# A change to a kernel

A Trainium2 kernel in raw Bass. Each change is traced through the code before it is run; then its result is given, and at the end why.

## The inputs

From the reference program:

~~~python
D_MODEL = 1024
BATCH = 1
SEQ = 256
DEPTH = 1
CHUNK = 64
N_MEM = 256
EPS = 1e-6
SB_HEADS = 8
SB_HEAD_DIM = 64
SB_WIDTH = SB_HEADS * SB_HEAD_DIM
SB_Q_BLOCK = 128
GDN_HEADS = 4
GDN_HEAD_DIM = 128
GDN_WIDTH = GDN_HEADS * GDN_HEAD_DIM
CONV_WIDTH = 4
X_HEADS = 4
X_HEAD_DIM = D_MODEL // X_HEADS
PEER_HEADS = 8
PEER_KEYS = 128
PEER_EXPERTS = PEER_KEYS * PEER_KEYS
PEER_TOPK = 16
PEER_QDIM = 256
PEER_TOKEN_BLOCK = 128
IN_SPLIT_SIZES = (SB_WIDTH, SB_WIDTH, SB_WIDTH, GDN_WIDTH, GDN_WIDTH, GDN_WIDTH, GDN_WIDTH,
                  GDN_HEADS, GDN_HEADS, D_MODEL, D_MODEL)
IN_COLS = 3 * SB_WIDTH + 4 * GDN_WIDTH + 2 * GDN_HEADS + 2 * D_MODEL
GLA_HEADS = 4
GLA_DK = 128
GLA_DV = 128
GLA_LOWRANK = 16
GLA_TAU = 16.0
GLA_QK = GLA_HEADS * GLA_DK
GLA_V = GLA_HEADS * GLA_DV
SGU_GROUPS = 4
SGU_GROUP_DIM = 128
SGU_BLOCK = 128
SGU_W = SGU_GROUPS * SGU_GROUP_DIM
PEER_DKEY = 256
PEER_NKEYS = 128
PEER_EXPERTS_2 = PEER_NKEYS * PEER_NKEYS
def setup_inputs(seed=0):
    out = dict(first_inputs(seed))
    for name, value in second_inputs(seed + 1).items():
        if name != "x":
            out[name + "_2"] = value
    return out
def setup_inputs(seed=0):
    import zlib
    import numpy as np
    out = dict(_drawn_inputs(seed))
    spreads = {}
    factors = {'g_cross': 3.327,
     'g_mem': 2.79,
     'gla_norm_g_2': 67.424,
     'sgu_ln_g_2': 154.462,
     'sgu_ln_b_2': 156.218,
     'sgu_b_2': 74.261,
     'g_peer': 3.065,
     'norm2_g_2': 21.175}
    for name, (base, spread) in spreads.items():
        noise = np.random.default_rng([zlib.crc32(name.encode()), seed]).standard_normal(out[name].shape)
        drawn = base * np.exp(spread * noise) if base else spread * noise
        out[name] = __import__('jax').numpy.asarray(drawn.astype(out[name].dtype))
    for name, factor in factors.items():
        out[name] = (out[name] * factor).astype(out[name].dtype)
    return out
~~~

## The kernel

This version passes the check below. Parts that the changes do not touch are left out, as marked.

~~~python
import numpy as np
import concourse.bass as bass
from concourse import mybir
from contextlib import ExitStack
F32 = mybir.dt.float32
F32R = mybir.dt.float32r
U32 = mybir.dt.uint32
ALU = mybir.AluOpType
ACT = mybir.ActivationFunctionType
AX = mybir.AxisListType
D = 1024
WR = 4
UR = 8
FD = 640
RAW_COLS = 512
# ... lines 16 to 21 stand in the diff
NEG = -1e30
# ... lines 23 to 56 left out
        self.handle, self.by, self.count, self.values = handle, by, 0, {}
    def up(self, *step):
        self.count += self.by
        self.values[step] = self.count
        return self.handle, self.by
    def at(self, *step):
        return self.handle, self.values.get(step, 1) if Signal.counting else self.values[step]
    def now(self):
        return self.handle, self.count
class Ring:
# ... lines 67 to 78 left out
    def index(self, use):
        return (self.turn.get(use, 0) if Signal.counting else self.turn[use]) % len(self.places)
# ... lines 81 to 96 left out
    def wait_ge(self, *a):
        return self
    def then_inc(self, *a):
        return self
    def matmul(self, *a, **k):
        return self
# ... lines 103 to 114 left out
T_GATHER = {1: (351, 1.75), 2: (1268, 2.0)}
# ... lines 116 to 122 stand in the diff
LATER = 91
def dense_beat(l, c):
    return T_DENSE[l][0] + T_DENSE[l][1] * c
def dense_act(l, n):
    return dense_beat(l, 4 * n + 3) + 1
def gate_out(l, t, j):
    return T_GATE[l, t][0] + T_GATE[l, t][1] * (j + 1) + 1.4
# ... lines 130 to 146 left out
    return FIRST_SCORE[j] if (l, t) == (1, 0) else sel_beat(l, t, j) + (-4 if j else 5)
# ... lines 148 to 153 stand in the diff
        sb = lambda name, shape, dt=F32: ctx.enter_context(nc.sbuf_tensor(name, shape, dt))
# ... lines 155 to 159 left out
        VH, VL = sb("v_hi", [128, 2, D - RAW_COLS], F32R), sb("v_lo", [128, 2, D - RAW_COLS], F32R)
        SPARE = sb("spare_sb", [128, 4 * RAW_COLS])
        AB0 = sb("ab_sb", [128, 1024])
        BIG = sb("big_sb", [128, 32768])
        WSH, WSL = sb("wsm_hi", [128, 128], F32R), sb("wsm_lo", [128, 128], F32R)
        CST = sb("cst_sb", [128, C_END * 128])
        VEC = sb("vec_sb", [128, V_END])
        X = sb("x_sb", [128, 2, D])
        NT = sb("nt_sb", [128, 4096])
# ... lines 169 to 173 left out
        ROW = sb("row_sb", [128, D])
        SUB = sb("sub_sb", [128, 2, 256])
        SM = sb("sm_sb", [128, 420])
        with ExitStack() as early:
            GL = early.enter_context(nc.sbuf_tensor("g_lo", [128, 2, 256], F32R))
# ... lines 179 to 182 left out
        H = sb("h_sb", [128, 128])
        with ExitStack() as early:
            GH = early.enter_context(nc.sbuf_tensor("g_hi", [128, 2, 256], F32R))
        EF = sb("ef_sb", [128, 2, 2, 128])
        NP = ctx.enter_context(nc.psum_tensor("bank_n", [128, 1024], F32))
        banks = [NP[:, 0:512], NP[:, 512:1024]] + [ctx.enter_context(nc.psum_tensor(f"bank{i}", [128, 512], F32)) for i in range(2, 8)]
# ... lines 189 to 239 left out
        GM = BIG[:, :].rearrange("p (b c t) -> p b c t", b=2, c=128)
        UB = [BIG[:, i * D:(i + 1) * D] for i in range(UR)]
# ... lines 242 to 248 left out
        TN = [tb3, ta3]
# ... lines 250 to 257 stand in the diff
        LSL = [NT[:, 0:FD], CST[:, C_US * 128:C_US * 128 + FD], CST[:, C_US * 128 + FD:C_US * 128 + 2 * FD]] + [
            SPARE[:, i * FD:(i + 1) * FD] for i in range(3)]
        sums = [[banks[0], banks[1]], [banks[4], banks[5]]]
        total = [sums[0][0][:, 0:D - FD], [sums[1][0][:, :], sums[1][1][:, :]]]
# ... lines 262 to 276 left out
        x_in, mem_in, w_in, kq_in, mq_in, tq_in, sub_in, u_in, ut_in, v_in, low_in, out_in = slots = [
            [landing(f"{n}{i}") for i in range(k)] for n, k in (
                ("x_in", 2), ("mem_in", 2), ("w_in", WR), ("kq_in", 4), ("mq_in", 4), ("tq_in", 4), ("sub_in", 6), ("u_in", UR), ("ut_in", DR), ("v_in", 6), ("low_in", 6), ("out", 2))]
        ring_a, ring_b, ring_c, ring_m = Ring(banks[2:4]), Ring(banks[4:6]), Ring(banks[6:8]), Ring(banks[0:2])
# ... lines 281 to 307 left out
        pooled = lambda k: k % POOLDOT == 1
        def sync_program(e):
# ... lines 310 to 334 left out
            def weights():
# ... lines 336 to 338 left out
                def up(t, half_, beats):
                    for n in range(2):
                        yield beats[n]
                        chunk(("up", 1, t, half_, n), UP[1, half_] + n, (mix_p, "up", 1, t, half_, n))
# ... lines 343 to 387 left out
                    yield from query(1, h, b)
# ... lines 389 to 395 stand in the diff
                    chunk(("in2", n), 58 + n, (split_v, "lo", ("in2", n)))
                def up(t, h, n):
                    chunk(("up", 2, t, h, n), UP[2, h] + n, (mix_p, "up", 2, t, h, n))
# ... lines 399 to 432 left out
            def rows():
                yield 119.5
# ... lines 435 to 444 stand in the diff
                e.dma_start(WLR, a["wlr"]).then_inc(*wlr_in.up("all"))
                e.dma_start(SGB, a["sgub"]).then_inc(*sgub_in.up("all"))
                yield 1077
                e.wait_ge(*sel_p.at("s", 1, 1, 3))
                e.dma_start(SUB[:, 0, :], a["subk2"]).then_inc(*subk2_in.up("all"))
                yield 1136
# ... lines 451 to 457 stand in the diff
                    n = subkey_place(t, h)
# ... lines 459 to 465 left out
                e.wait_ge(*proj_p.at("mm", ("mv", 3)))
                for h in range(2, 6):
                    load(0, h)
                for t, h, b in ((0, 6, FIRST_SEL[0] + 12), (1, 4, T_SEL[1, 1][0] + 10)):
                    yield b
                    e.wait_ge(*sel_p.at("s", 1, t, 0))
                    load(t, h)
                    load(t, h + 1)
            def dense(l):
                for c in range(128):
                    yield dense_beat(l, c - DR) + 0.2 if c >= DR else (352, 1250)[l - 1]
                    if c == 0:
                        e.wait_ge(*proj_p.at("mm", ("mv", 3) if l == 1 else ("in2", 15)))
                    if c >= DR:
                        e.wait_ge(*dense_p.at("c", l, c - DR))
# ... lines 481 to 490 stand in the diff
                        if s - 6 < 128 - TAIL:
                            e.wait_ge(*val_v.at("vl", l, s - 6))
                        e.wait_ge(*val_p.at("whole", l, s - 6))
                    lo_ = FD if ts == (0,) else 0
# ... lines 495 to 501 stand in the diff
                                    X[:, t, h * 512:(h + 1) * 512]).then_inc(*out_in[t].up(h))
            in_turn(first(), weights(), weights2(), rows(), subkeys(), dense(1), values(1), dense(2), values(2), store())
            for t in range(2):
                e.wait_ge(*out_in[t].at(1))
        def tensor_program(e):
# ... lines 507 to 587 left out
            def gdn(t):
# ... lines 589 to 720 left out
            def row(what, l, ring, place, beat):
                yield beat
                for h in range(2):
                    bk = take(ring, ("row", what, l, h), (row_a, what, l, h))
                    if h == 0:
                        e.wait_ge(*row_in.at(what, l))
                    e.matmul(bk[:, :], cm(C_UI)[0:1, :], place[0:1, h * 512:(h + 1) * 512], start=True, stop=True).then_inc(*row_p.up(what, l, h))
# ... lines 728 to 805 left out
            def mixer1(t):
                if t == 0:
                    yield from up(1, 0, 0, OSB[0], (169.4, 172.8), [stick_a.at("out", 0, 1)])
                    yield from up(1, 0, 1, OG[0], (176.2, 179.6), [gdn_v.at(0, "og")])
                    yield from square(("sq", 1), 0, 213, mix_v.at("mg", 1, 0, 1))
                else:
                    yield from up(1, 1, 0, OSB[1], (288, 291.4), [stick_a.at("out", 1, 1)])
                    yield from up(1, 1, 1, OG[1], (295, 298.4), [gdn_v.at(1, "og")])
                    yield from square(("sq", 1), 1, 302, mix_v.at("mg", 1, 1, 1))
                yield from cross(t)
            def mixer2(t):
                s = 46 * t
                yield from up(2, t, 0, Y2[t][:, 0:512], (1201 + s, 1204.4 + s), [gla_v.at(t, "ya")])
                yield from up(2, t, 1, Y2[t][:, 512:1024], (1208 + s, 1211.5 + s), [sgu_v.at(t, "yb")])
                yield from square(("sq", 2), t, 1217 + s, mix_v.at("mg", 2, t, 1))
            def peer_norm(l, t):
                b = {(1, 0): 294, (1, 1): 292 + LATER, (2, 0): 1234, (2, 1): 1280}[l, t]
                yield from transposed(ring_a, ("peer", l), t, N[:, t, :], (b, b + 0.8), "n3", norm_a)
            def queries(l, t):
# ... lines 825 to 838 left out
            def scores(l, t):
# ... lines 840 to 852 left out
            def experts(l, t):
                yield T_GATE[l, 1][0] - 5 if t else T_GATE[l, t][0] - 6
                bk = take(ring_c, ("et", l, t), (gate_v, "eq", l, 1, 31) if t else (gate_a, "et", l, 0))
                e.wait_ge(*sel_v.at("er", l, t, 3))
                for w in range(2):
                    i = e.transpose(hs(bk, w), EF[:, t, w, :], ident)
                i.then_inc(*gate_p.up("et", l, t))
            def dense(l):
                for c in range(128):
                    yield dense_beat(l, c)
                    if c % 4 == 0:
                        bk = take(ring_b, ("h", l, c // 4), (dense_a, "h", l, c // 4))
                        if c == 0:
                            e.wait_ge(*norm_a.at("tab", "peer", l, 1, 1))
                    e.wait_ge(*ut_in[c % DR].at(l, c))
                    for k in range(8):
                        i = e.matmul(hs(bk, c % 4), UT[:, c % DR, k * 128:(k + 1) * 128], TN[1][:, k, :], start=k == 0, stop=k == 7)
                    i.then_inc(*dense_p.up("c", l, c))
            def gates(l, t):
# ... lines 872 to 877 left out
                else:
                    e.wait_ge(*dot_v.at("mu", l, 7))
                e.transpose(bk[:, 0:128], GATE[:, 1, :] if t else H[:, :], ident).then_inc(*gate_p.up("at", l, t))
                for j in range(32):
                    yield T + dt * j + 2
                    place = ab[j % len(ab)]
                    bk = take(ring_a, ("gm", l, t, j), (gate_v if t and groups_before(l, j) else gate_a, "gm", l, t, j))
                    e.wait_ge(*gate_a.at("sc", l, t, j))
                    for n in range(4):
# ... lines 887 to 895 stand in the diff
                        for x in range(2):
                            take(ring_b, ("sums", l, x), (fin_v, "fin", l, 1, 1))
                    yield T_VAL[l][0] + T_VAL[l][1] * s - 0.5
                    e.wait_ge(*v_in[vslot(s)].at(l, s))
                    if s == 0:
                        e.wait_ge(*gate_a.at("gm", l, 1, 31))
# ... lines 902 to 913 stand in the diff
                        if part == 0:
                            e.wait_ge(*val_a.at("gh", l, s))
                        else:
                            e.wait_ge(*val_v.at(("", "gl", "vl")[part], l, s))
                        for w, t in enumerate(ts):
                            i = e.matmul(total[1][1] if t else total[0], x[:, w, :], y[:, b, (0 if t else FD - RAW_COLS):],
                                         start=part == 0 and s == 0, stop=False)
                        if part:
                            i.then_inc(*val_p.up(f"p{part}", l, s))
# ... lines 923 to 1001 left out
            def sgu(t):
                yield (1129, 1196)[t]
                bk = take(ring_c, ("sgu", t), (sgu_v, t, "yb"))
# ... lines 1005 to 1008 left out
                for g in range(4):
                    e.matmul(hs(bk, g), hs(XC, g), hs(SWT, g), start=True, stop=False)
# ... lines 1011 to 1021 stand in the diff
# ... lines 1022 to 1024 left out
            def squares(step, src, beats, ready):
                for h in range(2):
                    yield beats[h]
                    for r in ready[h]:
                        e.wait_ge(*r)
                    if h == 0 and norm_a.count:
                        e.wait_ge(*norm_a.now())
                    act(half(JUNK, h), half(src, h), ACT.Square, accum_out=small(1, "sq", *step, h)).then_inc(*norm_a.up("sq", *step, h))
# ... lines 1033 to 1044 left out
            def norm_mem():
                for t in range(2):
                    yield from squares(("mem", t), MN[:, t, :], (22 + t, 22.3 + t), [[mem_in[t].at("mem")], []])
            def split_one(use, beat):
                yield beat
                (wh, wl), free = (ring_s2 if second(use) else ring_s).take(use, (proj_p, "mm", use))
                for f in free:
                    e.wait_ge(*f)
# ... lines 1053 to 1061 stand in the diff
                e.wait_ge(*wsm_in.at("all"))
# ... lines 1063 to 1147 left out
            def gdn(t):
# ... lines 1149 to 1250 left out
            def row(what, l, place, beat):
                yield beat
                for h in range(2):
                    e.wait_ge(*row_p.at(what, l, h))
                    copy(half(place, h), ring_c.place(("row", what, l, h))[:, :]).then_inc(*row_a.up(what, l, h))
            def mixer1(t):
# ... lines 1257 to 1286 left out
            def peer_norm(l, t):
# ... lines 1288 to 1300 left out
            def queries(l, t):
                for j in range(4):
                    yield turned_beat(l, t, j)
                    e.wait_ge(*sel_p.at("q", l, t, 2 * j + 1))
                    if j or t:
                        e.wait_ge(*sel_p.at("s", l, *((t, j - 1) if j else (0, 3))))
                    elif l == 2:
                        e.wait_ge(*sgu_p.at(1))
                    copy(SW[:, 0:512], ring_c.place(("q", l, t, j))[:, :]).then_inc(*sel_a.up("qt", l, t, j))
            def softmax(l, t):
                for j in range(4):
                    yield sel_beat(l, t, j) + 23
                    F = SV[:, j % 2, :]
                    e.wait_ge(*sel_v.at("nb", l, t, j))
                    for h in range(2):
                        act(GATE[:, t, j * 32 + h * 16:j * 32 + (h + 1) * 16], F[:, 192 + 16 * h:208 + 16 * h], ACT.Exp,
                            bias=F[:, 224 + h:225 + h], accum_out=F[:, 226 + h:227 + h]).then_inc(*sel_a.up("ge", l, t, j, h))
            def experts(l):
# ... lines 1319 to 1330 left out
            def dense(l):
# ... lines 1332 to 1349 left out
            def gates(l, t):
# ... lines 1351 to 1359 left out
                e.wait_ge(*gate_a.now())
                def place_out(j):
                    done = groups_before(l, j) if t else 0
                    part = lying(l, done)[1]
                    if j == 0:
                        e.wait_ge(*sel_p.at("q", l, 1, 7))
                    if done < 32:
                        e.wait_ge(*gate_p.at("mm", l, t, j))
                        copy(GM[:, t, part, 4 * j:4 * j + 4], by_chunk(ring_a.place(("gm", l, t, j))[:, :])[:, part, :]).then_inc(*gate_a.up("gm", l, t, j))
                for j in range(32):
                    yield T + dt * j + 1
                    place = ab[j % len(ab)]
                    e.wait_ge(*gate_v.at("eq", l, t, j))
                    for n in range(4):
                        i = copy(hs(place, n), hs(place, n), GATE[:, t, 4 * j + n:4 * j + n + 1])
                    i.then_inc(*gate_a.up("sc", l, t, j))
                    if j:
                        yield gate_out(l, t, j - 1)
                        place_out(j - 1)
# ... lines 1379 to 1385 stand in the diff
                    if s > 1:
                        e.wait_ge(*val_p.at("p1", l, s - 2))
                        e.wait_ge(*val_v.at("vl", l, s - 2))
                    elif s == 0:
                        e.wait_ge(*dense_p.at("c", l, 127))
                    copy(VH[:, b, :], VSL[vslot(s)][:, RAW_COLS:D]).then_inc(*val_a.up("vh", l, s))
# ... lines 1392 to 1406 stand in the diff
                    yield from squares(("n2", t), X[:, t, :], (b, b + 0.6), [[norm_v.at("fin", 1, t, h)] for h in range(2)])
                    yield from hi(norm_a, ("n2",), T2[t], t, (1049.5 + 34 * t, 1050 + 34 * t), [norm_v.at("tab", "n2", t, h) for h in range(2)])
            def keys():
                for t in range(2):
                    for n in range(4):
                        yield ((1055, 1058.5, 1076.5, 1080), (1087.5, 1091, 1094.3, 1097.7))[t][n]
                        dst = (K2 if n < 2 else V2)[t][:, n % 2 * 256:n % 2 * 256 + 256]
                        bk = (ring_a if n < 2 else ring_b).place(("kv", n))
                        e.wait_ge(*kv_p.at("kv", n, t))
                        copy(dst, bk[:, t * 256:(t + 1) * 256]).then_inc(*kv_a.up(n, t))
# ... lines 1417 to 1437 left out
            def gla(t):
# ... lines 1439 to 1462 left out
                if t == 0:
                    yield at(1121)
                    e.wait_ge(*gla_p.at(t, "kv", 0))
                    copy(ST2, ring_c.place(("gla", t, "kv", 0))[:, :]).then_inc(*gla_a.up(t, "st", 0))
# ... lines 1467 to 1474 left out
            def sgu(t):
                yield (1122.5, 1189.5)[t]
                e.wait_ge(*sgu_v.at(t, "xc"))
# ... lines 1478 to 1487 stand in the diff
                return e.tensor_tensor(out, x, y, op)
            def ts(out, x, s1, op0, s2=None, op1=None):
                return e.tensor_scalar(out, x, s1, s2, op0, op1) if op1 is not None else e.tensor_scalar(out, x, s1, None, op0)
            def stt(out, x, s, y, op0, op1):
                return e.scalar_tensor_tensor(out, x, s, y, op0, op1)
            def mean(step, beats):
# ... lines 1494 to 1496 left out
                ts(s0, s0, D * EPS, ALU.add).then_inc(*norm_v.up("s0", *step))
# ... lines 1498 to 1500 left out
                ts(m, s1, s0, ALU.add, 1.0 / D, ALU.mult).then_inc(*norm_v.up("ms", *step))
# ... lines 1502 to 1594 left out
            def gdn(t):
# ... lines 1596 to 1733 left out
            def mixer1(t):
# ... lines 1735 to 1742 left out
                for n in range(2):
# ... lines 1744 to 1754 left out
                    for h in (2 * n, 2 * n + 1):
                        ts(PP[t][:, h, :], PP[t][:, h, :], rc[:, h:h + 1], ALU.mult).then_inc(*cross_v.up("pn", t, h))
                yield from square(("co", 1), t, (281.1 + s2, 288 + s2))
            def mixer2(t):
                s = 46 * t
                yield from up(2, t, 0, GA2[t][0], (1205 + s, 1209 + s))
                yield from up(2, t, 1, GA2[t][1], (1212 + s, 1216 + s))
                yield from square(("sq", 2), t, (1224.3 + s, 1231.7 + s))
            def weighted(what, l, t, dst, beats):
                for h in range(2):
                    yield beats[h]
                    if h == 0:
                        e.wait_ge(*norm_g.at(what, l, t))
                        e.wait_ge(*row_a.at("peer" if what == "peer" else "final", l, 1))
                    stt(half(dst, h), half(X[:, t, :], h), small(1, "r", what, l, t), half(ROW, h), ALU.mult, ALU.mult).then_inc(
                        *norm_v.up("n3" if what == "peer" else "fin", *(("peer",) if what == "peer" else ()), l, t, h))
            def peer_norm(l, t):
                b = {(1, 0): 288.6, (1, 1): 288.6 + LATER, (2, 0): 1232, (2, 1): 1278}[l, t]
# ... lines 1773 to 1779 stand in the diff
                S2 = SW[:, 512:1024]
# ... lines 1781 to 1783 left out
                for j in range(4):
# ... lines 1785 to 1794 left out
                    for v in range(4):
                        yield beat(v)
                        if v == 0:
                            e.wait_ge(*sel_p.at("s", l, t, j))
# ... lines 1799 to 1875 left out
            def experts(l):
                T, dt = T_DOT[l]
                for k in range(128):
                    g = UB[k % UR]
                    yield T + dt * k
                    if not pooled(k):
                        if k == 0:
                            e.wait_ge(*norm_a.at("np", l, 1))
                        e.wait_ge(*u_in[k % UR].at(l, k))
                        e.tensor_tensor_reduce(g, g, NP[:, :], 1.0, 0.0, ALU.mult, ALU.add, H[:, k:k + 1]).then_inc(*dot_v.up("dot", l, k))
            def weights(l):
                T, dt = T_DOT[l]
                for k in range(15, 128, 16):
                    yield T + dt * min(k + 9, 131)
                    hb = H[:, k - 15:k + 1]
                    e.wait_ge(*dot_a.at("act", l, k // 16))
                    e.wait_ge(*sel_v.at("gf", l, 0, k // 32))
                    tt(hb, hb, GATE[:, 0, k - 15:k + 1], ALU.mult).then_inc(*dot_v.up("mu", l, k // 16))
            def gates(l, t):
# ... lines 1895 to 1906 left out
                for j in range(32):
# ... lines 1908 to 1913 left out
                    elif j == 0:
                        e.wait_ge(*(gate_p.at("mm", l, 1, 31) if t == 0 else proj_p.at("mm", ("mv", 3) if l == 1 else ("in2", 15))))
                    tt(place.rearrange("p (w j c) -> p w j c", w=2, j=4), io.unsqueeze(1).unsqueeze(1).broadcast_to([128, 2, 4, 128]),
                       which[:, :, 4 * j:4 * j + 4].unsqueeze(3).broadcast_to([128, 2, 4, 128]), ALU.is_equal).then_inc(*gate_v.up("eq", l, t, j))
# ... lines 1918 to 1924 left out
            def dense(l):
                for n in range(32):
                    done, p = gates_before(l, n), dense_place(l, n)
                    yield dense_act(l, n) + (6 if l == 1 else 2.5)
                    if done:
                        e.wait_ge(*gate_a.at("gm", l, 1, done - 1))
                        e.wait_ge(*dense_a.at("h", l, n))
                        x = GM[:, 1, 4 * p:4 * p + 4, 0:4 * done]
                        tt(x, x, HB[n % 4][:, :, 0:4 * done], ALU.mult).then_inc(*dense_v.up("w", l, n))
# ... lines 1934 to 1946 stand in the diff
                    gh, gl = [x[:, b, 0:n * 128].rearrange("p (a t) -> p a t", a=n) for x in (GH, GL)]
                    e.wait_ge(*val_a.at("gh", l, s))
                    tt(gl, gs, f32(gh), ALU.subtract).then_inc(*val_v.up("gl", l, s))
# ... lines 1950 to 1960 stand in the diff
                yield 965
                e.wait_ge(*val_v.now())
# ... lines 1963 to 1965 left out
                tt(r4(SWT), r4(SWT), cm4(C_SG), ALU.mult).then_inc(*sgu_v.up("mask"))
# ... lines 1967 to 1972 stand in the diff
            def gla(t):
# ... lines 1974 to 1979 left out
                stt(s1, s1, 0.0, s0, ALU.min, ALU.subtract).then_inc(*gla_v.up(t, "la"))
# ... lines 1981 to 2018 left out
            def sgu(t):
# ... lines 2020 to 2029 left out
                ts(sm, sm, -1.0 / 512, ALU.mult).then_inc(*sgu_v.up(t, "mean"))
                e.wait_ge(*sgu_v.now())
                ts(XC, SV2[t], sm, ALU.add).then_inc(*sgu_v.up(t, "xc"))
                yield b + 5
                e.wait_ge(*sgu_a.at(t))
                ts(m, ss, 1.0 / 512, ALU.mult, EPS, ALU.add).then_inc(*sgu_v.up(t, "m"))
# ... lines 2036 to 2039 left out
                stt(XC, XC, r, LNR[:, 0:512], ALU.mult, ALU.mult).then_inc(*sgu_v.up(t, "xr"))
                e.wait_ge(*sgu_v.now())
                tt(XC, XC, LNR[:, 512:1024], ALU.add).then_inc(*sgu_v.up(t, "vn"))
# ... lines 2043 to 2046 left out
                else:
# ... lines 2048 to 2056 stand in the diff
                return e.tensor_tensor(out, x, vec(V_MHALF) if n == 1 else vec(V_MHALF).broadcast_to([128, n]), ALU.pow)
            def rstd(step, beat):
                yield beat
                e.wait_ge(*norm_v.at("ms", *step))
                root(small(1, "r", *step), small(1, "ms", *step), 1).then_inc(*norm_g.up(*step))
            def norms():
                yield 5.5
                e.wait_ge(*vec_in.at("all"))
                yield from rstd(("x", 0), 6)
                yield from rstd(("x", 1), 7)
                yield from rstd(("mem", 0), 24)
                yield from rstd(("mem", 1), 31)
                yield from rstd(("cross", 0), 229)
                yield from rstd(("peer", 1, 0), 290.5)
                yield from rstd(("cross", 1), 229 + LATER)
                yield from rstd(("peer", 1, 1), 290.5 + LATER)
                yield from rstd(("fin", 1, 0), 1042.5)
                yield from rstd(("n2", 0), 1046)
                yield from rstd(("fin", 1, 1), 1077.5)
# ... lines 2076 to 2083 stand in the diff
                root(small(8, "r8", t), small(8, "ss", t), 8).then_inc(*gdn_g.up(t, "r8"))
                yield gdn_beat(t, 152.4)
                e.wait_ge(*gdn_v.at(t, "f2"))
                root(small(4, "fac", t), small(4, "fac", t), 4).then_inc(*gdn_g.up(t, "fac"))
            def gather(out, table, k):
                return e.indirect_dma_start(out, None, table, bass.IndirectOffsetOnAxis(ap=IDX[:, k:k + 1], axis=0))
            def rows(l):
                T, dt = T_GATHER[l]
                for k in range(128):
# ... lines 2093 to 2095 left out
                    if k == 0:
                        e.wait_ge(*proj_p.at("mm", ("mv", 3) if l == 1 else ("in2", 15)))
                    if l == 2 and k in (0, 2):
                        e.wait_ge(*mix_p.at("sq", 2, 1, k // 2))
                    if k >= UR:
                        e.wait_ge(*(dot_a if pooled(k - UR) else dot_v).at("dot", l, k - UR))
                    gather(UB[k % UR], a[f"u{l}"], k).then_inc(*u_in[k % UR].up(l, k))
            def dots(l):
                T, dt = T_GATHER[l]
                for k in range(1, 128, POOLDOT):
                    yield T + dt * (k + 6) + 0.9
                    if k == 1:
# ... lines 2108 to 2114 stand in the diff
                        e.wait_ge(*dot_v.at("mu", l, 7))
                    if n >= LOWS + 6:
                        e.wait_ge(*low_v.at(l, n - 6))
                    elif n == LOWS + 3:
                        e.wait_ge(*dense_p.at("c", l, 127))
                    elif 3 <= n < LOWS + 3:
                        e.wait_ge(*low_v.at(l, n - 3))
                    gather(LSL[low_slot(n)], a[f"vl{l}"], n).then_inc(*low_in[low_slot(n)].up(l, n))
# ... lines 2123 to 2157 left out
def lay_out(i):
# ... lines 2159 to 2176 left out
    chunked = lambda u: u.reshape(128, 128, 8, 128).transpose(1, 3, 2, 0).reshape(128, 128, 1024)
# ... lines 2178 to 2197 left out
    out = {
# ... lines 2199 to 2201 left out
        "subk1": f("peer_subkeys")[0].transpose(0, 3, 1, 2).reshape(8, 128, 256),
# ... lines 2203 to 2210 stand in the diff
    import concourse.bacc as bacc
# ... lines 2212 to 2215 left out
    aps["out"] = nc.dram_tensor("out_0_dram", (256, D), F32, kind="ExternalOutput").ap()
# ... lines 2217 to 2219 left out
~~~

## The check

Each version is built for the chip and then run in the instruction-level simulator with its race detector on. The run must end, and the outputs must be finite and agree with the reference within bounds. A version can fail by a data race, a semaphore race, a deadlock, NaN or inf, wrong values, a read of memory that it has not written, or a refusal by the build. The simulator fills memory that was never written with NaN and refuses most reads of bytes that still belong to an earlier tile.

## Change 1, to the kernel above

~~~diff
--- before.py
+++ after.py
@@ -16,6 +16,7 @@
 DR = 4
 TAIL = 8
 POOLDOT = 3
+FULL = (1, 2)
 P_NORM2, P_STICK1, P_GDN1 = -1, 6, 4
 P_TILE1 = ((0, 0), (1, 0))
 EPS = 1e-6
@@ -116,7 +117,9 @@
 T_DOT = {1: (359, 1.75), 2: (1282, 2.0)}
 T_DENSE = {1: (396, 2.05), 2: (1290, 2.4)}
 T_GATE = {(1, 0): (598, 1.7), (1, 1): (510, 1.7), (2, 0): (1545, 1.7), (2, 1): (1470.3, 1.7)}
-T_VAL = {1: (768, 2.1), 2: (1713, 2.4)}
+T_VAL = {1: (768, 2.1, 2.85), 2: (1713, 2.4, 3.2)}
+T_ROW = {1: (590, 4.6), 2: (1536, 4.6)}
+EARLY = 38
 T_LOW = {1: (600, 2.3), 2: (1547, 2.3)}
 LOWS = 24
 LOW_PACE = 1.15
@@ -148,6 +151,8 @@
 def low_slot(n):
     return n % 3 if n < LOWS else (n - LOWS) % 6
 def low_beat(l, n):
+    if l in FULL:
+        return T_ROW[l][0] + T_ROW[l][1] * n if n < EARLY else T_VAL[l][0] + T_VAL[l][2] * (n - EARLY)
     return T_LOW[l][0] + T_LOW[l][1] * n if n < LOWS else T_VAL[l][0] + T_VAL[l][1] * LOW_PACE * (n - LOWS)
 def build(nc, a):
     with ExitStack() as ctx:
@@ -250,8 +255,11 @@
         XS2, T2 = [B2(5120, 1024), B2(2048, 1024)], [k8(B2(3072, 1024)), k8(B2(4096, 1024))]
         GLU = {1: ACT.Gelu, 2: ACT.Gelu_apprx_tanh}
         CORD = list(range(64, 128)) + list(range(64))
-        STEPS = [(c, (0, 1)) for c in CORD[:-TAIL]] + [(c, (t,)) for t in range(2) for c in CORD[-TAIL:]]
-        LAST = (127, 127 + TAIL)
+        BOTH = [(c, (0, 1)) for c in CORD[:-TAIL]] + [(c, (t,)) for t in range(2) for c in CORD[-TAIL:]]
+        steps = lambda l: [(c, (1,)) for c in CORD] if l in FULL else BOTH
+        last = lambda l, t: 127 + TAIL * (t == 1 and l not in FULL)
+        gated = lambda l: (1,) if l in FULL else (0, 1)
+        step_of = lambda l, c: CORD.index(c)
         VSL = [SW[:, 0:D], SW[:, D:2 * D]] + [NT[:, o:o + D] for o in (3072, 1024, 2048)] + [AB0[:, :]]
         vslot = lambda s: s % 6
         HB = [NT[:, o:o + 512].rearrange("p (c t) -> p c t", c=4) for o in (1024, 1536, 3072, 3584)]
@@ -389,7 +397,10 @@
             def weights2():
                 for n in range(4):
                     yield 860 + 32 * n
-                    e.wait_ge(*val_v.at("gl", 1, STEPS.index((79 + 16 * n, (0, 1)))))
+                    if 1 in FULL:
+                        e.wait_ge(*sel_p.at("q", 1, 1, 7))
+                    else:
+                        e.wait_ge(*val_v.at("gl", 1, step_of(1, 79 + 16 * n)))
                     chunk(("kv", n), 54 + n, (kv_p, "kv", n, 1))
                 for n in range(16):
                     yield 1085 + 3.4 * n if n < 4 else (1097, 1102, 1113, 1119, 1126, 1133, 1139, 1146, 1154, 1159, 1165, 1171)[n - 4]
@@ -435,10 +446,10 @@
                 e.wait_ge(*stick_a.at("out", 0, 1))
                 e.dma_start(ROW[0:1, :], a["rows"][R_PEER:R_PEER + 1, :]).then_inc(*row_in.up("peer", 1))
                 yield T_VAL[1][0] + 10
-                e.wait_ge(*gate_p.at("mm", 1, 0, 31))
+                e.wait_ge(*gate_p.at("mm", 1, gated(1)[0], 31))
                 e.dma_start(ROW[0:1, :], a["rows"][R_FINAL:R_FINAL + 1, :]).then_inc(*row_in.up("final", 1))
                 yield 960
-                e.wait_ge(*val_p.at("p1", 1, STEPS.index((127, (0, 1)))))
+                e.wait_ge(*val_p.at("p1", 1, step_of(1, 127)))
                 e.dma_start(LNR[0:1, :], a["rows"][R_LN:R_LN + 1, :]).then_inc(*row_in.up("ln", 1))
                 e.dma_start(SWT, a["sguw"]).then_inc(*sguw_in.up("all"))
                 e.dma_start(GUP, a["gup"]).then_inc(*gup_in.up("all"))
@@ -451,7 +462,7 @@
                 e.wait_ge(*norm_v.at("fin", 1, 1, 1))
                 e.dma_start(ROW[0:1, :], a["rows"][R_NORM2:R_NORM2 + 1, :]).then_inc(*row_in.up("peer", 2))
                 yield T_VAL[2][0] + 10
-                e.wait_ge(*gate_p.at("mm", 2, 0, 31))
+                e.wait_ge(*gate_p.at("mm", 2, gated(2)[0], 31))
                 e.dma_start(ROW[0:1, :], a["rows"][R_FINAL2:R_FINAL2 + 1, :]).then_inc(*row_in.up("final", 2))
             def subkeys():
                 def load(t, h):
@@ -481,10 +492,10 @@
                     e.dma_start(UT[:, c % DR, :], a[f"ut{l}"][4 * dense_place(l, c // 4) + c % 4]).then_inc(*ut_in[c % DR].up(l, c))
             def values(l):
                 table = a[f"v{l}"]
-                for s, (c, ts) in enumerate(STEPS):
-                    yield max(dense_beat(l, 125), gate_out(l, 0, 30)) + s if s < 6 else T_VAL[l][0] + T_VAL[l][1] * (s - 5)
+                for s, (c, ts) in enumerate(steps(l)):
+                    yield max(dense_beat(l, 125), gate_out(l, gated(l)[0], 30)) + s if s < 6 else T_VAL[l][0] + T_VAL[l][1] * (s - 5)
                     if s < 2 or s == 5:
-                        e.wait_ge(*gate_p.at("mm", l, 0, 31))
+                        e.wait_ge(*gate_p.at("mm", l, gated(l)[0], 31))
                     elif s < 5:
                         e.wait_ge(*(dense_v.at("w", l, 31) if s < 4 else dense_p.at("c", l, 127)))
                     else:
@@ -495,7 +506,7 @@
                     e.dma_start(VSL[vslot(s)][:, lo_:D], table[c, :, lo_:D]).then_inc(*v_in[vslot(s)].up(l, s))
             def store():
                 for t in range(2):
-                    yield T_VAL[2][0] + T_VAL[2][1] * LAST[t] + 10
+                    yield T_VAL[2][0] + T_VAL[2][1] * last(2, t) + 10
                     for h in range(2):
                         e.wait_ge(*norm_v.at("fin", 2, t, h))
                         e.dma_start(a["out"][t * 128:(t + 1) * 128, h * 512:(h + 1) * 512],
@@ -887,9 +898,10 @@
                         i = e.matmul(hs(bk, n), hs(place, n), hs(place, 4 + n), start=True, stop=True)
                     i.then_inc(*gate_p.up("mm", l, t, j))
             def values(l):
-                for s, (c, ts) in enumerate(STEPS):
+                for s, (c, ts) in enumerate(steps(l)):
                     b = s % 2
                     n = len(ts)
+                    whole = s >= 128 - TAIL
                     gh, gl = [x[:, b, 0:n * 128].rearrange("p (a t) -> p a t", a=n) for x in (GH, GL)]
                     if s == 0:
                         yield T_VAL[l][0]
@@ -902,12 +914,12 @@
                         e.wait_ge(*gate_v.at("gm", l, 1, 31))
                         e.wait_ge(*dense_v.at("w", l, 31))
                     if 1 in ts:
-                        i = e.matmul(total[1][0], GM[:, 1, c, :], VSL[vslot(s)][:, 0:RAW_COLS], start=s == 0, stop=s == LAST[1])
-                    if n == 1:
+                        i = e.matmul(total[1][0], GM[:, 1, c, :], VSL[vslot(s)][:, 0:RAW_COLS], start=s == 0, stop=s == last(l, 1))
+                    if whole:
                         i = e.matmul(total[1][1] if 1 in ts else total[0], GM[:, ts[0], c, :], VSL[vslot(s)][:, (RAW_COLS if 1 in ts else FD):D],
-                                     start=False, stop=s == LAST[ts[0]])
+                                     start=False, stop=s == last(l, ts[0]))
                     i.then_inc(*val_p.up("whole", l, s))
-                    if n == 1:
+                    if whole:
                         continue
                     for part, (x, y) in enumerate(((gh, VH), (gl, VH), (gh, VL))):
                         yield T_VAL[l][0] + T_VAL[l][1] * s + 0.6 * part
@@ -1011,11 +1023,11 @@
                     i = e.matmul(hs(bk, g), cm(C_UI)[0:1, :], hs(SGB, g), start=False, stop=True)
                 i.then_inc(*sgu_p.up(t))
             in_turn(norm_x(), norm_mem(), proj(), gdn(0), stick(0), row("peer", 1, ring_c, ROW, 124), mixer1(0), memory(), stick(1),
-                    peer_norm(1, 0), gdn(1), queries(1, 0), scores(1, 0), mixer1(1), experts(1, 0), peer_norm(1, 1), queries(1, 1), scores(1, 1),
-                    dense(1), experts(1, 1), gates(1, 1), gates(1, 0), values(1), row("final", 1, ring_c, ROW, T_VAL[1][0] + 20),
+                    peer_norm(1, 0), gdn(1), queries(1, 0), scores(1, 0), mixer1(1), peer_norm(1, 1), queries(1, 1), scores(1, 1),
+                    dense(1), experts(1, 1), gates(1, 1), values(1), row("final", 1, ring_c, ROW, T_VAL[1][0] + 20),
                     row("ln", 1, ring_c, LNR, 970), norm_2(), keys(), proj2(), gla(0), sgu(0), gla(1), sgu(1),
-                    row("peer", 2, ring_c, ROW, 1161), mixer2(0), mixer2(1), peer_norm(2, 0), queries(2, 0), scores(2, 0), experts(2, 0),
-                    peer_norm(2, 1), queries(2, 1), scores(2, 1), dense(2), experts(2, 1), gates(2, 1), gates(2, 0), values(2),
+                    row("peer", 2, ring_c, ROW, 1161), mixer2(0), mixer2(1), peer_norm(2, 0), queries(2, 0), scores(2, 0),
+                    peer_norm(2, 1), queries(2, 1), scores(2, 1), dense(2), experts(2, 1), gates(2, 1), values(2),
                     row("final", 2, ring_c, ROW, T_VAL[2][0] + 20))
         def scalar_program(e):
             def act(out, in_, func, scale=1.0, bias=0.0, **kw):
@@ -1053,9 +1065,9 @@
                 w, landed = weight(use)
                 e.wait_ge(*landed)
                 if use == ("in2", 0):
-                    e.wait_ge(*val_v.at("gl", 1, STEPS.index((55, (0, 1)))))
+                    e.wait_ge(*(low_v.at(1, 127) if 1 in FULL else val_v.at("gl", 1, step_of(1, 55))))
                 elif use == ("in2", 1):
-                    e.wait_ge(*val_p.at("whole", 1, LAST[1]))
+                    e.wait_ge(*val_p.at("whole", 1, last(1, 1)))
                 copy(wh, w).then_inc(*split_a.up("hi", use))
             def splits():
                 yield 7.5
@@ -1379,7 +1391,7 @@
                 yield gate_out(l, t, 31)
                 place_out(31)
             def values(l):
-                for s, (c, ts) in enumerate(STEPS[:128 - TAIL]):
+                for s, (c, ts) in enumerate(steps(l)[:128 - TAIL]):
                     b, n = s % 2, len(ts)
                     yield T_VAL[l][0] + T_VAL[l][1] * s - (5 if s < 3 else 2)
                     e.wait_ge(*v_in[vslot(s)].at(l, s))
@@ -1392,15 +1404,18 @@
                     yield T_VAL[l][0] + T_VAL[l][1] * s - (1 if s else 0.5)
                     if s == 0:
                         e.wait_ge(*dense_v.at("w", l, 31))
-                        e.wait_ge(*gate_a.at("gm", l, 0, 31))
-                        e.wait_ge(*gate_v.at("eq", l, 0, 31))
+                        e.wait_ge(*(gate_v.at("gm", l, 1, 31) if l in FULL else gate_a.at("gm", l, 0, 31)))
+                        e.wait_ge(*(gate_p.at("et", l, 1) if l in FULL else gate_v.at("eq", l, 0, 31)))
                     if s > 1:
                         e.wait_ge(*val_p.at("p2", l, s - 2))
                     gs = GM[:, ts[0]:ts[-1] + 1, c, :]
                     copy(GH[:, b, 0:n * 128].rearrange("p (a t) -> p a t", a=n), gs).then_inc(*val_a.up("gh", l, s))
             def final(l, t):
-                b = T_VAL[l][0] + T_VAL[l][1] * LAST[t] + 4.5
-                yield from squares(("fin", l, t), X[:, t, :], (b, b + 0.4), [[fin_v.at("fin", l, 1, 0) if t else low_v.at(l, 127)], [fin_v.at("fin", l, t, t)]])
+                b = T_VAL[l][0] + T_VAL[l][1] * last(l, t) + 4.5
+                if t == 0 and l in FULL:
+                    b = low_beat(l, 127) + 8
+                yield from squares(("fin", l, t), X[:, t, :], (b, b + 0.4), [[fin_v.at("fin", l, 1, 0) if t else low_v.at(l, 127)],
+                                                                             [fin_v.at("fin", l, 1, 1) if t else low_v.at(l, 127) if l in FULL else fin_v.at("fin", l, 0, 0)]])
             def norm_2():
                 for t in range(2):
                     b = 1043.5 + 34 * t
@@ -1478,10 +1493,10 @@
                 act(SW[:, 512:1024], SW[:, 0:512], ACT.Square, accum_out=small(1, "sss", t)).then_inc(*sgu_a.up(t))
             in_turn(norm_x(), splits(), norm_mem(), proj(), silus(), betas(), gdn(0), stick(0), row("peer", 1, ROW, 126), mixer1(0), memory_hi(),
                     memory(), stick(1), gdn(1), peer_norm(1, 0), mixer1(1), queries(1, 0), softmax(1, 0), experts(1), peer_norm(1, 1),
-                    queries(1, 1), softmax(1, 1), dense(1), gates(1, 1), gates(1, 0), values(1), row("final", 1, ROW, T_VAL[1][0] + 21),
+                    queries(1, 1), softmax(1, 1), dense(1), gates(1, 1), values(1), row("final", 1, ROW, T_VAL[1][0] + 21),
                     row("ln", 1, LNR, 971), final(1, 0), final(1, 1), norm_2(), keys(), proj2(), gla(0), sgu(0), gla(1), sgu(1),
                     row("peer", 2, ROW, 1162), peer_norm(2, 0), queries(2, 0), softmax(2, 0), experts(2), peer_norm(2, 1),
-                    queries(2, 1), softmax(2, 1), dense(2), gates(2, 1), gates(2, 0), values(2), row("final", 2, ROW, T_VAL[2][0] + 21),
+                    queries(2, 1), softmax(2, 1), dense(2), gates(2, 1), values(2), row("final", 2, ROW, T_VAL[2][0] + 21),
                     final(2, 0), final(2, 1))
         def vector_program(e):
             def tt(out, x, y, op):
@@ -1773,7 +1788,9 @@
                 yield from mean(("peer", l, t), (b, b + 0.8))
                 yield from weighted("peer", l, t, N[:, t, :], (b + 2.4, b + 3))
             def final(l, t):
-                b = T_VAL[l][0] + T_VAL[l][1] * LAST[t] + 5
+                b = T_VAL[l][0] + T_VAL[l][1] * last(l, t) + 5
+                if t == 0 and l in FULL:
+                    b = low_beat(l, 127) + 8.5
                 yield from mean(("fin", l, t), (b, b + 0.8))
                 yield from weighted("fin", l, t, X[:, t, :], (b + 2.4, b + 3))
             def select(l, t):
@@ -1934,13 +1951,18 @@
             def lows(l):
                 for n in range(128):
                     yield low_beat(l, n) + 6
-                    dst = X[:, 0, 0:FD]
+                    dst = X[:, 0, :] if l in FULL else X[:, 0, 0:FD]
                     if n:
                         e.wait_ge(*low_v.at(l, n - 1))
-                    e.wait_ge(*low_in[low_slot(n)].at(l, n))
-                    stt(dst, LSL[low_slot(n)], H[:, n:n + 1], dst, ALU.mult, ALU.add).then_inc(*low_v.up(l, n))
+                    if l in FULL:
+                        if n % 16 == 0:
+                            e.wait_ge(*dot_v.at("mu", l, n // 16))
+                        e.wait_ge(*u_in[n % UR].at(l, 128 + n))
+                    else:
+                        e.wait_ge(*low_in[low_slot(n)].at(l, n))
+                    stt(dst, UB[n % UR] if l in FULL else LSL[low_slot(n)], H[:, n:n + 1], dst, ALU.mult, ALU.add).then_inc(*low_v.up(l, n))
             def values(l):
-                for s, (c, ts_) in enumerate(STEPS[:128 - TAIL]):
+                for s, (c, ts_) in enumerate(steps(l)[:128 - TAIL]):
                     b, n = s % 2, len(ts_)
                     yield T_VAL[l][0] + T_VAL[l][1] * s - 0.4
                     gs = GM[:, ts_[0]:ts_[-1] + 1, c, :]
@@ -1950,11 +1972,13 @@
                     yield T_VAL[l][0] + T_VAL[l][1] * s
                     tt(VL[:, b, :], VSL[vslot(s)][:, RAW_COLS:D], f32(VH[:, b, :]), ALU.subtract).then_inc(*val_v.up("vl", l, s))
             def sums_out(l, t):
+                if t == 0 and l in FULL:
+                    return
                 for m, (n0, n1) in enumerate(((0, RAW_COLS), (RAW_COLS, D)) if t else ((FD, D),)):
-                    yield T_VAL[l][0] + T_VAL[l][1] * LAST[t] + 3.2 + 0.5 * m
+                    yield T_VAL[l][0] + T_VAL[l][1] * last(l, t) + 3.2 + 0.5 * m
                     if t == 0:
                         e.wait_ge(*low_v.now())
-                    e.wait_ge(*val_p.at("whole", l, LAST[t]))
+                    e.wait_ge(*val_p.at("whole", l, last(l, t)))
                     xs = X[:, t, n0:n1]
                     tt(xs, xs, total[1][m] if t else total[0], ALU.add).then_inc(*fin_v.up("fin", l, t, m))
             def norm_2():
@@ -1967,6 +1991,8 @@
                 for t in range(2):
                     b = 1044.5 + 34 * t
                     yield from mean(("n2", t), (b, b + 0.8))
+                    if t == 0 and 1 in FULL:
+                        e.wait_ge(*val_p.at("whole", 1, last(1, 1)))
                     yield from scaled(("n2", t), XS2[t], X[:, t, :], (b + 2, b + 2.4))
                     yield from gained(("n2", t), T2[t], ring_c, V_N1, (b + 3.6, b + 4.4))
                     yield from lo(norm_v, norm_a, ("n2",), T2[t], t, (b + 5.7, b + 6.3))
@@ -2048,9 +2074,9 @@
                     e.wait_ge(*gla_v.at(1, "kd"))
                 tt(Y2[t][:, 512:1024], ring_c.place(("sgu", t))[:, :], SUT[t], ALU.mult).then_inc(*sgu_v.up(t, "yb"))
             in_turn(norm_x(0), norm_x(1), splits(), norm_mem(), conv(), betas(), gdn(0), stick(0), mixer1(0), memory_lo(), stick(1), gdn(1), peer_norm(1, 0),
-                    experts(1), weights(1), select(1, 0), mixer1(1), peer_norm(1, 1), select(1, 1), gates(1, 1), dense(1), gates(1, 0), lows(1),
+                    experts(1), weights(1), select(1, 0), mixer1(1), peer_norm(1, 1), select(1, 1), gates(1, 1), dense(1), lows(1),
                     values(1), sums_out(1, 0), sums_out(1, 1), final(1, 0), final(1, 1), norm_2(), gla(0), sgu(0), gla(1), sgu(1),
-                    mixer2(0), mixer2(1), peer_norm(2, 0), experts(2), weights(2), select(2, 0), peer_norm(2, 1), select(2, 1), gates(2, 1), dense(2), gates(2, 0),
+                    mixer2(0), mixer2(1), peer_norm(2, 0), experts(2), weights(2), select(2, 0), peer_norm(2, 1), select(2, 1), gates(2, 1), dense(2),
                     lows(2), values(2), sums_out(2, 0), sums_out(2, 1), final(2, 0), final(2, 1))
         def gpsimd_program(e):
             def root(out, x, n):
@@ -2076,8 +2102,8 @@
                 yield from rstd(("n2", 1), 1080)
                 yield from rstd(("peer", 2, 0), 1233.5)
                 yield from rstd(("peer", 2, 1), 1279.5)
-                yield from rstd(("fin", 2, 0), T_VAL[2][0] + T_VAL[2][1] * LAST[0] + 6)
-                yield from rstd(("fin", 2, 1), T_VAL[2][0] + T_VAL[2][1] * LAST[1] + 6)
+                yield from rstd(("fin", 2, 0), T_VAL[2][0] + T_VAL[2][1] * last(2, 0) + 6)
+                yield from rstd(("fin", 2, 1), T_VAL[2][0] + T_VAL[2][1] * last(2, 1) + 6)
             def gdn(t):
                 yield gdn_beat(t, 67.2)
                 e.wait_ge(*gdn_v.at(t, "a1"))
@@ -2108,7 +2134,18 @@
                         e.wait_ge(*norm_v.at("n3", "peer", l, 0, 1))
                     e.wait_ge(*u_in[k % UR].at(l, k))
                     e.tensor_tensor(UB[k % UR], UB[k % UR], N[:, 0, :], ALU.mult).then_inc(*dot_g.up("dot", l, k))
+            def value_rows(l):
+                for n in range(128):
+                    yield low_beat(l, n)
+                    if n < UR:
+                        e.wait_ge(*(dot_a if pooled(128 + n - UR) else dot_v).at("dot", l, 128 + n - UR))
+                    else:
+                        e.wait_ge(*low_v.at(l, n - UR))
+                    gather(UB[n % UR], a[f"vl{l}"], n).then_inc(*u_in[n % UR].up(l, 128 + n))
             def lows(l):
+                if l in FULL:
+                    yield from value_rows(l)
+                    return
                 for n in range(128):
                     yield low_beat(l, n)
                     if n == 0:
@@ -2203,8 +2240,8 @@
         "subk2": np.concatenate([f("peer_k1_2")[0].T, f("peer_k2_2")[0].T], axis=1),
         "sguw": f("sgu_w_2")[0].transpose(2, 0, 1).reshape(128, 512),
         "sgub": f("sgu_b_2")[0].reshape(1, 512),
-        "u1": f("peer_u")[0], "ut1": chunked(f("peer_u")[0]), "vl1": f("peer_v")[0][:, :FD], "v1": f("peer_v")[0].reshape(128, 128, D).transpose(1, 0, 2),
-        "u2": f("peer_u_2")[0], "ut2": chunked(f("peer_u_2")[0]), "vl2": f("peer_v_2")[0][:, :FD], "v2": f("peer_v_2")[0].reshape(128, 128, D).transpose(1, 0, 2),
+        "u1": f("peer_u")[0], "ut1": chunked(f("peer_u")[0]), "vl1": f("peer_v")[0], "v1": f("peer_v")[0].reshape(128, 128, D).transpose(1, 0, 2),
+        "u2": f("peer_u_2")[0], "ut2": chunked(f("peer_u_2")[0]), "vl2": f("peer_v_2")[0], "v2": f("peer_v_2")[0].reshape(128, 128, D).transpose(1, 0, 2),
     }
     return {k: np.ascontiguousarray(v) for k, v in out.items()}
 def kernel(**inputs):
~~~

### Trace

1. Diff in order.
 - Constants: FULL = (1, 2), T_VAL gains a third number, T_ROW, EARLY = 38, and a new low_beat branch.
 - STEPS becomes steps(l): for both layers 128 steps, each (c, (1,)). last is 127 for both tiles; gated is (1,).
 - sync: weights2 waits on sel_p; ROW and LNR waits use gated/step_of; values and store use the new tables.
 - tensor: `whole = s >= 128 - TAIL` replaces `n == 1`; experts(l, 0) and gates(l, 0) leave in_turn.
 - scalar: split waits, the s == 0 waits before GH, final's waits; gates(l, 0) leaves.
 - vector: lows adds rows from UB to X[:, 0, :]; sums_out(l, 0) returns at once; norm_2 gains a wait; gates(l, 0) leaves.
 - gpsimd: value_rows gathers into UB under u_in keys 128 + n. Host: vl1 and vl2 become full width.

2. Does UB collide with GM? BIG has 32768 columns, so GM[:, 0] is columns 0 to 16383 and GM[:, 1] the rest. UB is eight blocks of 1024, columns 0 to 8191, all in half 0. With gates(l, 0) gone, and `gs = GM[:, ts[0]:ts[-1] + 1, c, :]` at ts = (1,), no printed line of values touches half 0. The halves are disjoint there.

3. UB slot hand-over. n = 0 waits on dot at 128 + 0 - 8 = 120, slot 120 % 8 = 0; n = 7 waits on 127, slot 7. Pooled ones are 121, 124, 127 and go to dot_a. n = 8 waits low_v(0), n = 60 waits low_v(52), n = 127 waits low_v(119). The vector waits u_in.at(l, 128 + n), the full sixteen for that gather, and only one gather per slot is outstanding. Each overwrite has its reader's completion behind it, so no partial DMA count can satisfy a wait.

4. Key order in u_in. rows(1) runs from 351 and ends near 573; value_rows(1) runs 590 to 768 + 2.85 * 89 = 1021.65; rows(2) starts at 1268. Counts rise in the emitted order. For layer 2, the last pool product is at 1268 + 2 * 133 + 0.9 = 1534.9, before T_ROW's 1536. No wait on gpsimd precedes its own producer.

5. H before its read. weights(1) ends at 359 + 1.75 * 131 = 588.25; the first lows is at 596. Layer 2: 1511.25 against 1542. n = 0, 16, ..., 112 wait on mu 0, 1, ..., 7, covering columns 16i to 16i + 15. H is written before use.

6. The accumulation in X. Each stt waits low_v(n - 1), so the read-after-write on the vector queue has a semaphore, which the Trainium skill's VectorE page requires even on one engine. dst is [128, 1024], UB[n % UR] is [128, 1024], the scalar is [128, 1]: legal for scalar_tensor_tensor, all in SBUF. H holds act times gate for 8 * 16 = 128 picks, and IDX[:, k] indexes the same experts in the full-width table. The sum is what total[0] plus the lows gave.

7. PSUM groups. At s = 0, total[1][0] gets start=True, and total[1][1] gets start at part 0. Only w = 0 runs, with x[:, 0, :] of 128 columns and y from column 0, 512 wide: D - RAW_COLS = 512. At s = 60, start is False. At s = 120, whole is True, so columns 512 to 1023 go raw into total[1][1]; ts[0] is 1. s = 127 stops both. Under the skill's PSUM page, a start clears bits over its bank, and each bank has one start here. c runs through CORD once, so no chunk is dropped or doubled.

8. GL and GH. GH is released before EF is allocated, so EF may lie on it. `gate_p.at("et", l, 1)` says the PE has read EF[:, 1]; with experts(l, 0) gone, the remaining use of EF[:, 0] is the selection, before the vector's w 31, which scalar waits for. GL is written after val_a gh. Lines 179 to 182 are left out, but its readers in the selection and softmax precede that chain.

9. Does any printed wait still name a removed step? `gate_p.at("mm", l, 0, 31)` became gated. `gate_v.at("eq", l, 0, 31)` and gate_a gm 0 became the t = 1 forms. `fin_v.at("fin", l, 0, 0)` is chosen only outside FULL. The ring release (gate_a, "et", l, 0) sits inside the experts(l, 0) call. Lines 1351 to 1359 are unseen. Nothing printed is left dangling.

10. V slots written earlier. SW and AB0 now wait on mm l 1 31, the last PE read of gate places now that t = 0 is gone. NT slots keep dense_v w 31 and dense_p 127. The sync beats, 652 to 657, follow the last dense load near 648. Reuse at s = 6 waits vl 0 and whole 0; vl in turn waits for vh. Covered.

11. weights2 early load. The old wait was on gl alone, which does not cover the raw PE read of GM[:, 1, c]; so the old place must be in half 0, beyond UB: chunks 64 to 127, columns 8192 to 16383. Those are now unused by gates. If UT or query weights lie there, sel_p q 1 1 7 covers the queries, and sync has already waited dense_p c 127 at s = 4, beat 656, before 860. Suspicion answered by the queue's own earlier wait.

12. in2 splits. The first waits low_v(1, 127), after which no UB row is live; the second waits whole 127. Later ones follow on scalar.

13. final(l, 0) now runs before values end. Scalar at 1029.65 waits low_v 127, issued by the vector at 1027.65. mean then needs those squares; weighted needs norm_g at 1042.5, on gpsimd after its last gather at 1021.65. The PE needs vl up to s = 119, beat 1017.9, already issued. Layer 2: lows 127 at 2003.8, vl 119 at 1998.6, rstd at 2023.8, store at 2027.8. No cycle. JUNK's place is unseen; its first half waited on low_v 127 before too, and its second half formerly ran beside t = 1's tail.

14. XS2 and T2 may lie in half 1; the added `e.wait_ge(*val_p.at("whole", 1, last(1, 1)))` stands before scaled, and PE matmuls complete in order. LNR waits p1 of step 63, whose PE predecessors have read chunks 64 to 127.

15. sums_out(l, 0) is a generator that ends without a yield. in_turn is left out, so how it takes an empty one is not visible; nothing printed shows a fault.

16. Weighing: no fault followed from the printed lines. The riskiest new access is the value gather into UB, closed by `e.wait_ge(*low_v.at(l, n - UR))` and the dot waits for the first eight. Remaining doubt is over unseen aliases and in_turn. The forecast is that the version would pass.

Verdict before the run: it passes the check (chance of passing: 80 in 100).

### Result

The version deadlocked.

~~~text
DeadlockException: Deadlock detected!
simulate(): machine quiescent with 26 timeline(s) still parked — deadlock:
  core 0 I-16539: parked on SemWait { wait: SyncWait { sync_type: semaphore, id: 101, ant_name: Some("norm_v"), wait_mode: sem_ge_imm, wait_value: Some(59), wait_reg: None }, receive_overhead_ns: 29 }
  core 0 I-2724: parked on SemWait { wait: SyncWait { sync_type: semaphore, id: 101, ant_name: Some("norm_v"), wait_mode: sem_ge_imm, wait_value: Some(58), wait_reg: None }, receive_overhead_ns: 35 }
[cut]
~~~

## Trying a fix

The cut message shows two waits on norm_v, for 58 and 59; it names no engines. Likely they are the later square-root input and scaled half of ("n2", 0). With last(1, 1) cut from 135 to 127, vector final(1, 1) starts at 1039.7, and its weighted step at 1042.1 waits for norm_g of ("fin", 1, 1). The n2 mean follows at 1044.5 and 1045.3. In gpsimd's norms, ("n2", 0) at 1046 precedes ("fin", 1, 1) at 1077.5. So gpsimd waits for an n2 sum queued behind vector's wait for the root queued behind it. Before, the weighted step stood at 1058.9. The repair must order the roots as vector does; moving the gpsimd line keeps the earlier finish. Layer 2 already has that order.

~~~diff
--- before.py
+++ after.py
@@ -2098,6 +2098,6 @@
                 yield from rstd(("peer", 1, 1), 290.5 + LATER)
                 yield from rstd(("fin", 1, 0), 1042.5)
+                yield from rstd(("fin", 1, 1), 1043)
                 yield from rstd(("n2", 0), 1046)
-                yield from rstd(("fin", 1, 1), 1077.5)
                 yield from rstd(("n2", 1), 1080)
                 yield from rstd(("peer", 2, 0), 1233.5)
~~~

Vector issues the mean of ("fin", 1, 1) by 1040.5, before its wait at 1042.1, so gpsimd can supply that root and then meet the n2 mean. The first root needs only the mean at 1030.95, after all value gathers, so no new cycle appears. Counts of norm_g follow the new queue order. A race over a left-out alias, never reached before, is the main risk; it weighs moderately against passing. Chance of passing: 70 in 100.

The patched version passed the check.

The run confirms that the new order of the roots ends the deadlock and that nothing it hid fails the check; the patched version was not run on a chip. It cures the fault and adds no wait. `("fin", 1, 0)` stays at 1042.5, next on gpsimd after the last value gather at 1021.65, and the vector's first weighted step for tile 0 stands at 1032.55; the vector may still wait there for that root, without a cycle. Calling the parked waits n2 steps was a guess resting on left-out lines.

## Why change 1 failed

The deciding rule comes from the code: each queue runs in order, so when an engine waits for one reply before it issues the next request, the engine that answers must not have the next request queued ahead of that reply. Before the change, `final(1, 1)` began at 1056.5, after the n2 mean of tile 0 and before that of tile 1, which agreed with the list in `norms`. The Trainium skill's page "Debugging Trainium Hangs" names unsatisfiable semaphore waits as a cause of hangs, so a chip would hang too (not run).

The trace in hindsight. Step 13 failed. It followed `final(l, 0)`, noted "weighted needs norm_g at 1042.5", and wrote "No cycle" without tracing `final(1, 1)`, whose beat also moved with `last`. Step 4's "No wait on gpsimd precedes its own producer" was a similar overclaim: it checked the gathers and pool products, not the list in `norms`. Step 16's "no fault followed from the printed lines" was therefore false as well: the deciding beats of `final`, `norm_2` and `norms` are all printed.

The diff left the fixed beats 1046 and 1077.5 alone while it rewrote the `last(2, t)` lines just below. Setting the vector's 1042.1 beside its 1044.5 would have shown the reversal, and the patched version puts the list back in line with it.

Step 5 has a wrong number. Layer 2's last `weights` beat is 1282 + 2.0 * 131 = 1544, not 1511.25, so it comes after the first `lows` at 1542. The conclusion stands, because n = 0 waits only on mu 0, at 1282 + 2.0 * 24 = 1330, and mu 7 is first needed at n = 112.

To carry over. When a change moves the beats of one engine's steps, list the order of every handshake on each engine that answers them, including fixed-beat lists the diff leaves alone, and check that no reply an engine waits for is queued behind a request which that engine issues only after the wait.
